# A change to a kernel

A Trainium2 kernel in Tile for eight cores. Each change is traced through the code before it is run; then its result is given, and at the end why.

## The inputs

From the reference program:

~~~python
D_MODEL = 1024
BATCH = 1
SEQ = 512
DEPTH = 2
GRID_W = 64
CTX_LEN = 256
N_MIXERS = 2
N_ATTN_LAYERS = (DEPTH + 1) // 2
N_SSM_LAYERS = DEPTH // 2
HEAD_DIM = 128
N_HEADS = D_MODEL // HEAD_DIM
N_KV_HEADS = 2
KV_REP = N_HEADS // N_KV_HEADS
Q_BLOCK = 128
ROPE_THETA = 10000.0
SSM_GROUP = 16
SSM_GROUPS = D_MODEL // SSM_GROUP
SSM_STATE = 64
STEP_MIN = 1e-3
STEP_MAX = 1e-1
D_FF = 2816
CONV_W = 3
N_MOD = 6
EPS = 1e-6
kernel_name = "hybrid_attn_s5_convffn_dit"
~~~

The reference program's inputs, by name, type and shape, before any split over the cores:

~~~text
x: bfloat16 [1, 512, 1024]
c: bfloat16 [1, 1024]
ctx: bfloat16 [1, 256, 1024]
c_ctx: bfloat16 [1024]
w_mod: bfloat16 [2, 1024, 6144]
b_mod: bfloat16 [2, 6144]
g_pre_mix: bfloat16 [2, 1024]
g_post_mix: bfloat16 [2, 1024]
g_pre_ffn: bfloat16 [2, 1024]
g_post_ffn: bfloat16 [2, 1024]
w_qkv: bfloat16 [1, 1024, 1536]
q_norm_g: bfloat16 [1, 128]
k_norm_g: bfloat16 [1, 128]
w_o: bfloat16 [1, 1024, 1024]
ssm_lambda_re: bfloat16 [1, 2, 64, 64]
ssm_lambda_im: bfloat16 [1, 2, 64, 64]
ssm_log_step: bfloat16 [1, 2, 64]
ssm_b_re: bfloat16 [1, 2, 64, 64, 16]
ssm_b_im: bfloat16 [1, 2, 64, 64, 16]
ssm_c_re: bfloat16 [1, 2, 64, 16, 64]
ssm_c_im: bfloat16 [1, 2, 64, 16, 64]
ssm_d: bfloat16 [1, 1024]
w_glu_a: bfloat16 [1, 1024, 1024]
w_glu_b: bfloat16 [1, 1024, 1024]
w_up: bfloat16 [2, 1024, 5632]
conv_w: bfloat16 [2, 3, 5632]
conv_b: bfloat16 [2, 5632]
w_down: bfloat16 [2, 2816, 1024]
~~~

## The kernel

This version passes the check below.

~~~python
import math
import numpy as np
import concourse.bass as bass
from concourse import mybir
F32 = mybir.dt.float32
F16 = mybir.dt.float16
BF = mybir.dt.bfloat16
I32 = mybir.dt.int32
ACT = mybir.ActivationFunctionType
ALU = mybir.AluOpType
AX = mybir.AxisListType
GROUPS = [list(range(8))]
CORES = ("core_a", "core_b", "hbm")
EPS = 1e-6
KT = 8
NCTX, NLAT = 32, 64
FW = (128, 128, 96)
CTX, LAT = 0, 1
NS = (NCTX, NLAT)
SPECIFIC = (ACT.Exp, ACT.Ln, ACT.Silu, ACT.Tanh, ACT.Sin)
def input_shard_spec():
    return {
        "c": (None, CORES),
        "c_ctx": (CORES,),
        "w_mod": (None, CORES, None),
        "w_down": (None, CORES, None),
        "ssm_lambda_re": (None, None, CORES, None),
        "ssm_lambda_im": (None, None, CORES, None),
        "ssm_log_step": (None, None, CORES),
        "ssm_b_re": (None, None, CORES, None, None),
        "ssm_b_im": (None, None, CORES, None, None),
        "ssm_c_re": (None, None, CORES, None, None),
        "ssm_c_im": (None, None, CORES, None, None),
        "ssm_d": (None, CORES),
    }
def _consts():
    f16 = np.float16
    ident = np.eye(128, dtype=f16)
    rot = np.zeros((128, 128), f16)
    for i in range(64):
        rot[i + 64, i] = -1
        rot[i, i + 64] = 1
    perm = np.zeros((128, 96), f16)
    for q in range(48):
        perm[q if q < 16 else 32 + q - 16, q] = 1
        perm[15 - q if q < 16 else 32 + 31 - (q - 16), 48 + q] = 1
    row = np.repeat(np.arange(8, dtype=np.float32), 64)
    col = np.tile(np.arange(64, dtype=np.float32), 8)
    freq = (np.float32(10000.0) ** (-np.arange(32, dtype=np.float32) / np.float32(32))).astype(np.float32)
    ang = np.concatenate([row[:, None] * freq, col[:, None] * freq], axis=-1).T
    cos = np.concatenate([np.cos(ang)] * 2, 0).astype(f16)
    sin = np.concatenate([np.sin(ang)] * 2, 0).astype(f16)
    c16 = np.concatenate([ident, rot, perm, cos, sin], axis=1)
    pf = np.concatenate([np.arange(18), 15 - np.arange(16), np.arange(48)])
    pb = np.concatenate([17 - np.arange(18), np.arange(16), np.arange(48)])
    c32 = np.concatenate([np.tile(pf[None], (64, 1)), np.tile(pb[None], (64, 1))]).astype(np.float32)
    return np.ascontiguousarray(c16), np.ascontiguousarray(c32)
class K:
    def __init__(self, tc, ins, out):
        self.tc, self.nc, self.ins, self.out = tc, tc.nc, ins, out
        self.phase = []
        self.pre = None
        self.uid = 0
        self.ut = {}
        self.L = None
    def nosync(self, inst, other):
        self.tc.add_manual_dep(
            inst.ins, other.ins.name,
            mybir.DependencyInfo(mybir.DependencyClass.NoSync, mybir.DependencyReason.DATA), reason="order")
    def sync(self, inst, other):
        self.tc.add_manual_dep(
            inst.ins, other.ins.name,
            mybir.DependencyInfo(mybir.DependencyClass.Sync, mybir.DependencyReason.DATA), reason="gate")
    def table(self, name):
        p = self.nc.scalar.preload_act_table_set(name)
        for i in self.phase:
            self.nosync(p, i)
        self.phase = []
        self.pre = p
    def act(self, out, in_, func, **kw):
        i = self.nc.scalar.activation(out, in_, func, **kw)
        if func in SPECIFIC:
            if self.pre is not None:
                self.nosync(i, self.pre)
            self.phase.append(i)
        return i
    def t(self, shape, dt, name, tag=None, pool=None, **kw):
        self.uid += 1
        pool = pool or self.sb
        return pool.tile(shape, dt, name=f"{name}_{self.uid}", tag=tag or f"{name}_{self.uid}", **kw)
    def rt(self, shape, dt, tag, pool=None):
        self.uid += 1
        return (pool or self.rot_pool).tile(shape, dt, name=f"{tag}_{self.uid}", tag=tag, bufs=2)
    def e2(self, shape, dt):
        self.uid += 1
        return self.E.tile(shape, dt, name=f"e2_{self.uid}", tag="e2", bufs=4)
    def ps(self):
        self.uid += 1
        return self.pp.tile([128, 512], F32, name=f"mm_{self.uid}", tag="mm", bufs=3)
    def ps2(self):
        self.uid += 1
        return self.pp.tile([128, 1024], F32, name=f"pair_{self.uid}", tag="pair", bufs=2)
    def psx(self):
        self.uid += 1
        return self.pp.tile([128, 512], F32, name=f"pre_{self.uid}", tag="pre", bufs=1)
    def fill(self, n):
        for _ in range(n):
            if next(self.gen, None) is None:
                break
    def coll(self, out, in_, kind, pat):
        with self.tc.collective(replica_groups=GROUPS, shared_outs=[out], sems=1) as cc:
            (r,) = cc.sems
            i = cc.remote_dma_broadcast_einops(out, in_, remote_sem=r, **{kind: pat})
            cc.wait_inc(r, i, acquire=[out])
    def allgather(self, out, in_):
        self.coll(out, in_, "repeat", "R p f -> S p R f")
    def alltoall(self, out, in_):
        self.coll(out, in_, "rearrange", "R p S f -> S p R f")
    def evac(self, i, out, in_):
        if i % 2 == 0:
            return self.nc.vector.tensor_copy(out, in_)
        return self.act(out, in_, ACT.Identity)
    def run(self):
        tc, nc = self.tc, self.nc
        with tc.sbuf_pool(name="sb", bufs=1) as self.sb, tc.sbuf_pool(name="rot", bufs=2) as self.rot_pool, \
                tc.psum_pool(name="pp", bufs=1) as self.pp:
          with tc.sbuf_pool(name="early", bufs=1) as self.E:
            self.setup()
            self.gen = self.ssm_gen()
            self.ssm_angles()
            self.mods()
            self.xnorm()
            self.qkv()
            self.attend()
            self.wo(CTX)
            self.wo(LAT)
          with tc.sbuf_pool(name="late", bufs=1, reuse_waits="tile") as self.L:
            self.mod_send(1, 0, 6, self.wm1)
            self.table("silu_and_others")
            self.ffn_up(0, CTX)
            self.ffn_up(0, LAT)
            self.mod_finish()
            self.table("natural_log_exp_and_others")
            self.ffn_down(0, CTX)
            self.ffn_down(0, LAT)
            self.fill(1000)
            for s in (CTX, LAT):
                self.ffn_end(0, s)
            self.table("silu_and_others")
            self.ssm()
            self.table("natural_log_exp_and_others")
            self.glu_end()
            self.table("silu_and_others")
            self.ffn_up(1, LAT)
            self.table("natural_log_exp_and_others")
            self.ffn_down(1, LAT)
            self.ffn_end(1, LAT)
    def load(self, out, in_, gate=None):
        d = self.nc.sync.dma_start(out=out, in_=in_)
        if gate is not None:
            self.sync(d, gate)
        return d
    def setup(self):
        nc, ins, t = self.nc, self.ins, self.t
        self.pid = pid = nc.sync.partition_id()
        n16, n32 = _consts()
        k16, k32 = nc.inline_tensor(n16, name="k16"), nc.inline_tensor(n32, name="k32")
        self.H = H = (slice(0, 64), slice(64, 128))
        self.lst = t([128, 8], BF, "lst")
        self.lam = t([128, 2, 8], BF, "lam")
        for d in range(2):
            self.load(self.lst[H[d], :], ins["ssm_log_step"][0][d:d + 1, :].to_broadcast([64, 8]))
        for i, nm in enumerate(("ssm_lambda_re", "ssm_lambda_im")):
            for d in range(2):
                self.load(self.lam[H[d], i, :], ins[nm][0][d].rearrange("g n -> n g"))
        self.c32 = t([128, n32.shape[1]], F32, "c32", pool=self.E)
        self.load(self.c32[:], k32[:])
        self.cvec = t([128, 2], BF, "cvec")
        self.load(self.cvec[:, 0:1], ins["c_ctx"].rearrange("(p f) -> p f", f=1))
        self.load(self.cvec[:, 1:2], ins["c"].rearrange("o (p f) -> p (o f)", f=1))
        wm0 = self.wm0 = t([128, 6144], BF, "wm0", tag="wm")
        self.load(wm0[:, 0:2048], ins["w_mod"][0][:, 0:2048])
        self.xt = []
        for i in range(6):
            x = t([128, 1024], BF, "xt", pool=self.E)
            src = ins["ctx"][0] if i < 2 else ins["x"][0]
            r = i if i < 2 else i - 2
            self.load(x[:], src[128 * r:128 * r + 128, :])
            self.xt.append(x)
            if i == 0:
                self.c16 = t([128, 352], F16, "c16")
                self.load(self.c16[:], k16[:, 0:352])
                vr1 = t([96, 128], BF, "vr1", pool=self.E)
                self.load(vr1[:], ins["b_mod"].rearrange("l (m p) -> (l m) p", p=128))
                vr2 = t([67, 128], BF, "vr2", pool=self.E)
                for j, nm in enumerate(("g_pre_mix", "g_post_mix", "g_pre_ffn", "g_post_ffn")):
                    self.load(vr2[16 * j:16 * j + 16, :], ins[nm].rearrange("l (k p) -> (l k) p", p=128))
                for j, nm in enumerate(("q_norm_g", "k_norm_g", "ssm_d")):
                    self.load(vr2[64 + j:65 + j, :], ins[nm][:, :])
        self.ident, self.rotm, self.perm = (self.c16[:, a:b] for a, b in ((0, 128), (128, 256), (256, 352)))
        self.rope = t([128, 1024], F16, "rope", pool=self.E)
        self.cos, self.sin = self.rope[:, 0:512], self.rope[:, 512:1024]
        self.k16 = k16
        self.ones = t([128, 128], BF, "ones")
        nc.vector.memset(self.ones[:], 1.0)
        self.eps = t([128, 2], F32, "eps")
        nc.vector.memset(self.eps[:, 0:1], EPS)
        nc.vector.memset(self.eps[:, 1:2], 4 * EPS)
        self.vr1, self.vr2 = vr1, vr2
    def columns(self):
        nc, t = self.nc, self.t
        self.bT = t([128, 2, 6, 8], F32, "bT")
        p = self.ps()
        nc.tensor.matmul(p[:, 0:96], lhsT=self.vr1[:], rhs=self.ident[0:96, 0:96], start=True, stop=True)
        nc.vector.tensor_copy(self.bT[:].rearrange("p l m k -> p (l m k)"), p[:, 0:96])
        self.gT = t([128, 67], F32, "gT")
        p = self.ps()
        nc.tensor.matmul(p[:, 0:67], lhsT=self.vr2[:], rhs=self.ident[0:67, 0:67], start=True, stop=True)
        nc.vector.tensor_copy(self.gT[:], p[:, 0:67])
        self.gq = t([128, 2], F32, "gq")
        nc.vector.tensor_scalar(self.gq[:, 0:1], self.gT[:, 64:65], 128 ** -0.5, None, ALU.mult)
        nc.vector.tensor_copy(self.gq[:, 1:2], self.gT[:, 65:66])
        self.gd = self.gT[:, 66:67]
    def g(self, kind, l):
        o = 16 * kind + 8 * l
        return self.gT[:, o:o + 8]
    def bulk(self, gate):
        nc, ins, t, pid, H = self.nc, self.ins, self.t, self.pid, self.H
        self.wqkv = t([128, KT, 3, 128], BF, "wqkv", tag="e6", pool=self.E)
        wq = ins["w_qkv"][0].rearrange("(k p) n -> p k n", p=128)
        kv = (pid // 4) * 128
        for i, o in ((1, kv + 1024), (0, pid * 128), (2, kv + 1280)):
            self.load(self.wqkv[:, :, i, :], wq[:, :, bass.ds(o, 128)], gate)
        self.load(self.rope[:], self.k16[:, 352:], gate)
        self.load(self.wm0[:, 2048:6144], ins["w_mod"][0][:, 2048:6144], gate)
        self.raw = t([128, 2, 8, 16], BF, "raw")
        self.crow = t([128, 2, 2, 64], BF, "crow")
        for i in range(2):
            for d in range(2):
                self.load(self.raw[H[d], i], ins[("ssm_b_re", "ssm_b_im")[i]][0][d].rearrange("g n c -> n g c"), gate)
                self.load(self.crow[:, i, d, :], ins[("ssm_c_re", "ssm_c_im")[i]][0][d].rearrange("g c n -> (g c) n"), gate)
        xo = t([96, 1024], BF, "xo", pool=self.E)
        self.xo = [xo[64:96, :], xo[0:64, :]]
        for s, nm in ((CTX, "ctx"), (LAT, "x")):
            self.load(self.xo[s], ins[nm][0][bass.ds(pid * NS[s], NS[s]), :], gate)
        self.wo_w = t([128, 8, 1024], BF, "wo", tag="w16")
        src = ins["w_o"][0].rearrange("(k p) n -> p k n", p=128)
        for h in range(2):
            self.load(self.wo_w[:, 4 * h:4 * h + 4], src[:, 4 * h:4 * h + 4], gate)
        self.vr3 = vr3 = t([48, 128], BF, "vr3", pool=self.E)
        nc.gpsimd.memset(vr3[:], 0.0)
        for h in range(2):
            for ft in range(3):
                o, b, w = pid * 352 + (2816 * h + 128 * ft), 24 * h + 8 * ft, FW[ft]
                self.load(vr3[b:b + 6, 0:w], ins["conv_w"].rearrange("l t f -> (l t) f")[:, bass.ds(o, w)], gate)
                self.load(vr3[b + 6:b + 8, 0:w], ins["conv_b"][:, bass.ds(o, w)], gate)
        self.wu, self.wd = [], []
        self.load_ffn(0, gate)
        self.wm1 = self.t([128, 6144], BF, "wm1", tag="wm")
        self.load(self.wm1[:], ins["w_mod"][1], gate)
    def load_ffn(self, l, gate):
        ins, t, pid = self.ins, self.t, self.pid
        wu = t([128, KT, 2, 352], BF, "wu", tag="wu")
        src = ins["w_up"][l].rearrange("(k p) n -> p k n", p=128)
        for h in (1, 0):
            self.load(wu[:, :, h, :], src[:, :, bass.ds(pid * 352 + 2816 * h, 352)], gate)
        wd = t([128, 3, 1024], BF, "wd", tag="wd")
        self.load(wd[:, 0:2, :], ins["w_down"][l][0:256, :].rearrange("(k p) n -> p k n", p=128), gate)
        self.load(wd[0:96, 2, :], ins["w_down"][l][256:352, :], gate)
        self.wu.append(wu)
        self.wd.append(wd)
    def conv_cols(self):
        nc = self.nc
        self.cv = self.t([128, 48], F32, "cv")
        p = self.psx()
        nc.tensor.matmul(p[:, 0:48], lhsT=self.vr3[:], rhs=self.ident[0:48, 0:48], start=True, stop=True)
        nc.vector.tensor_copy(self.cv[:], p[:, 0:48])
    def mods(self):
        nc, t = self.nc, self.t
        self.table("silu_and_others")
        silu = self.silu = t([128, 2], F16, "silu")
        self.act(silu[:], self.cvec[:], ACT.Silu)
        self.modT = t([128, 2, 2, 6, 8], F32, "modT")
        self.G, self.S, self.PM = {}, {}, {}
        self.bulk(self.mod_send(0, 0, 2, self.wm0))
    def mod_send(self, l, m0, m1, wm):
        nc, t = self.nc, self.t
        nm = m1 - m0
        p = self.psx()
        pv = p[:, 0:nm * 16].rearrange("p (c s) -> p c s", s=2)
        for c in range(nm * 8):
            o = (m0 * 8 + c) * 128
            nc.tensor.matmul(pv[:, c, :], lhsT=wm[:, o:o + 128], rhs=self.silu[:], start=True, stop=True)
        mine = t([128, 2, nm * 8], F32, "modp")
        cp = nc.vector.tensor_copy(mine[:], pv.rearrange("p c s -> p s c"))
        every = t([128, 8, 2 * nm * 8], F32, "mode", tag="mode")
        self.allgather(every[:], mine[:].rearrange("p s c -> p (s c)"))
        self.pend = (l, m0, m1, every)
        return cp
    def mod_finish(self):
        nc, t = self.nc, self.t
        l, m0, m1, every = self.pend
        nm = m1 - m0
        red = t([128, 2, nm, 8], F32, "modr")
        nc.vector.reduce_sum(red[:].rearrange("p s m k -> p (s m k)"), every[:].rearrange("p r f -> p f r"), axis=AX.X)
        for s in range(2):
            nc.vector.tensor_add(self.modT[:, l, s, m0:m1, :], red[:, s], self.bT[:, l, m0:m1, :])
        if m0 <= 1 < m1:
            self.pre_vec(l, 0)
        if m0 <= 4 < m1:
            self.pre_vec(l, 1)
        for i, m in ((0, 2), (1, 5)):
            if m0 <= m < m1:
                pm = self.PM[l, i] = t([128, 2, 8], F32, "PM")
                for s in range(2):
                    nc.vector.tensor_mul(pm[:, s], self.modT[:, l, s, m, :], self.g(1 + 2 * i, l))
    def pre_vec(self, l, i):
        nc = self.nc
        g = self.G[l, i] = self.t([128, 2, 8], F32, "G")
        for s in range(2):
            nc.vector.scalar_tensor_tensor(g[:, s], self.modT[:, l, s, 3 * i + 1, :], 1.0, self.g(2 * i, l), ALU.add, ALU.mult)
        self.S[l, i] = self.modT[:, l, :, 3 * i, :]
    def xnorm(self):
        nc, t = self.nc, self.t
        ss = t([128, 6], F32, "ss")
        for i in (0, 1, 2, 3, 4, 5):
            junk = self.e2([128, 1024], BF)
            if i in (0, 2):
                nc.vector.scalar_tensor_tensor(junk[:], self.xt[i][:], 1.0, self.xt[i][:], ALU.mult, ALU.mult, accum_out=ss[:, i:i + 1])
            else:
                self.act(junk[:], self.xt[i][:], ACT.Square, accum_out=ss[:, i:i + 1])
        self.ssm_sin()
        self.table("natural_log_exp_and_others")
        self.columns()
        rs = t([128, 6], F32, "rs")
        dg = t([128, 6, 128], F16, "dg", pool=self.E)
        for a, b in ((0, 2), (2, 6)):
            self.rsqrt(rs[:, a:b], ss[:, a:b], 1.0 / 1024)
            for i in range(a, b):
                nc.vector.tensor_scalar(dg[:, i, :], self.ident, rs[:, i:i + 1], None, ALU.mult)
        self.hT = [t([128, KT, 256], F16, "hTc", tag="ev0"), t([128, KT, 512], F16, "hTl", tag="ev1")]
        self.mod_finish()
        G, S = self.G[0, 0], self.S[0, 0]
        for s, tiles in ((CTX, (0, 1)), (LAT, (2, 3, 4, 5))):
            N = 128 * len(tiles)
            for k in range(KT):
                if k % 2 == 0:
                    p2 = self.ps2()
                p = p2[:, 512 * (k % 2):512 * (k % 2) + 512]
                for j, i in enumerate(tiles):
                    nc.tensor.matmul(p[:, 128 * j:128 * j + 128], lhsT=self.xt[i][:, 128 * k:128 * k + 128], rhs=dg[:, i, :], start=True, stop=True)
                o = self.hT[s][:, k, :]
                if k % 2:
                    self.act(o, p[:, 0:N], ACT.Identity, scale=G[:, s, k:k + 1], bias=S[:, s, k:k + 1])
                else:
                    nc.vector.tensor_scalar(o, p[:, 0:N], G[:, s, k:k + 1], S[:, s, k:k + 1], ALU.mult, ALU.add)
    def own_x(self):
        nc, t = self.nc, self.t
        self.x = []
        for s in range(2):
            n = NS[s]
            p = self.psx()
            for k in range(KT):
                nc.tensor.matmul(p[:, k * n:(k + 1) * n], lhsT=self.xo[s][:, 128 * k:128 * k + 128], rhs=self.ident[(64, 0)[s]:(64, 0)[s] + n, (64, 0)[s]:(64, 0)[s] + n], start=True, stop=True)
            x = t([128, KT * n], F32, "x0", tag="x%d" % s, bufs=2)
            nc.vector.tensor_copy(x[:], p[:, 0:KT * n])
            self.x.append(x)
    def rsqrt(self, out, in_, scale, eps=0):
        P = in_.shape[0]
        w = in_.shape[1]
        ln = self.e2([P, w], F32) if w >= 256 else self.rt([P, w], F32, "ln%d" % w)
        self.act(ln[:], in_, ACT.Ln, scale=scale, bias=self.eps[0:P, eps:eps + 1])
        return self.act(out, ln[:], ACT.Exp, scale=-0.5)
    def qkv(self):
        nc, t = self.nc, self.t
        self.qT, self.kT = [None, None], [None, None]
        self.v = t([128, 6, 128], BF, "v", pool=self.E)
        def proj(s, which, p):
            N = 8 * NS[s]
            for k in range(KT):
                nc.tensor.matmul(p[:, 0:N], lhsT=self.wqkv[:, k, which, :], rhs=self.hT[s][:, k, :], start=(k == 0), stop=(k == KT - 1))
        def values(tiles):
            p = self.ps()
            for j, i in enumerate(tiles):
                h, c = (self.hT[0], i) if i < 2 else (self.hT[1], i - 2)
                for k in range(KT):
                    nc.tensor.matmul(p[:, 128 * j:128 * j + 128], lhsT=h[:, k, 128 * c:128 * c + 128], rhs=self.wqkv[:, k, 2, :], start=(k == 0), stop=(k == KT - 1))
            self.act(self.v[:, tiles[0]:tiles[-1] + 1, :].rearrange("p a b -> p (a b)"), p[:, 0:128 * len(tiles)], ACT.Identity)
        def square(p):
            sq = self.rt([128, 512], BF, "sq", self.E)
            self.act(sq[:], p, ACT.Square)
            return sq
        def stat(sq):
            p2 = self.ps()
            nc.tensor.matmul(p2[:], lhsT=self.ones[:], rhs=sq[:], start=True, stop=True)
            rb = self.e2([128, 512], F32)
            self.rsqrt(rb[:], p2[:], 1.0 / 128)
            return rb
        def norm(p, which, rb, N):
            qn = t([128, N], F16, "qn", pool=self.E)
            nc.vector.scalar_tensor_tensor(qn[:], p, self.gq[:, which:which + 1], rb, ALU.mult, ALU.mult)
            return qn
        def rope(qn):
            p3 = self.ps()
            nc.tensor.matmul(p3[:], lhsT=self.rotm, rhs=qn[:], start=True, stop=True)
            a = self.rt([128, 512], F16, "ra", self.E)
            b = self.rt([128, 512], F16, "rbb", self.E)
            nc.vector.tensor_mul(a[:], qn[:], self.cos)
            nc.vector.tensor_mul(b[:], p3[:], self.sin)
            q = t([128, 512], F16, "qr", pool=self.E)
            nc.vector.tensor_add(q[:], a[:], b[:])
            return q
        pc, pl = self.ps2(), self.ps2()
        proj(CTX, 1, pc[:, 0:256])
        proj(CTX, 0, pc[:, 256:512])
        sc = square(pc[:, 0:512])
        proj(LAT, 1, pl[:, 0:512])
        sk = square(pl[:, 0:512])
        rc = stat(sc)
        proj(LAT, 0, pl[:, 512:1024])
        sq = square(pl[:, 512:1024])
        self.kT[CTX] = norm(pc[:, 0:256], 1, rc[:, 0:256], 256)
        self.qT[CTX] = norm(pc[:, 256:512], 0, rc[:, 256:512], 256)
        rk = stat(sk)
        kn = norm(pl[:, 0:512], 1, rk[:], 512)
        values((0, 1))
        rq = stat(sq)
        qn = norm(pl[:, 512:1024], 0, rq[:], 512)
        self.kT[LAT] = rope(kn)
        values((2, 3, 4, 5))
        self.qT[LAT] = rope(qn)
        self.mod_send(0, 2, 6, self.wm0)
        self.own_x()
    def attend(self):
        nc, t = self.nc, self.t
        send = [t([128, 8, n], BF, "os", pool=self.E) for n in NS]
        self.orecv = [t([128, 8, n], BF, "or") for n in NS]
        tiles = [(CTX, 0), (CTX, 1), (LAT, 0), (LAT, 1), (LAT, 2), (LAT, 3)]
        st = {}
        def scores(i):
            s, qt = tiles[i]
            q = self.qT[s][:, 128 * qt:128 * qt + 128]
            p = self.ps2()
            nc.tensor.matmul(p[:, 256:512], lhsT=q, rhs=self.kT[CTX][:], start=True, stop=True)
            e = 512
            if s == LAT:
                nc.tensor.matmul(p[:, 512:1024], lhsT=q, rhs=self.kT[LAT][:], start=True, stop=True)
                e = 1024
            m = self.rt([128, 3], F32, "mx", self.E)
            nc.vector.tensor_reduce(m[:, 0:1], p[:, 256:e], axis=AX.X, op=ALU.max, negate=True)
            pr = self.rt([128, 768], F16, "pr", self.E)
            self.act(pr[:, 0:e - 256], p[:, 256:e], ACT.Exp, bias=m[:, 0:1], accum_out=m[:, 1:2])
            st[i] = [pr, m, (e - 256) // 128]
        def turn(i):
            pr, m, nk = st[i]
            nc.vector.reciprocal(m[:, 2:3], m[:, 1:2])
            dg = self.rt([128, 128], F16, "dgp", self.E)
            nc.vector.tensor_scalar(dg[:], self.ident, m[:, 2:3], None, ALU.mult)
            pT = self.rt([128, 6, 128], F16, "pT", self.E)
            for a, b in ((0, 2), (2, 6)):
                if a >= nk:
                    break
                p = self.ps()
                for kt in range(a, b):
                    nc.tensor.matmul(p[:, 128 * (kt - a):128 * (kt - a) + 128], lhsT=pr[:, 128 * kt:128 * kt + 128], rhs=dg[:], start=True, stop=True)
                self.evac(0 if a == 0 else 1, pT[:, a:b, :].rearrange("p a b -> p (a b)"), p[:, 0:128 * (b - a)])
            st[i].append(pT)
        def mix(i):
            s, qt = tiles[i]
            n = NS[s]
            pT, nk = st[i][3], st[i][2]
            p = self.ps()
            for kt in range(nk):
                nc.tensor.matmul(p[:, 0:128], lhsT=self.v[:, kt, :], rhs=pT[:, kt, :], start=(kt == 0), stop=(kt == nk - 1))
            nd = 128 // n
            self.act(send[s][:, nd * qt:nd * qt + nd, :].rearrange("p a b -> p (a b)"), p[:, 0:128], ACT.Identity)
            if i in (1, 5):
                self.alltoall(self.orecv[s][:], send[s][:])
        for i in range(8):
            if i < 6:
                scores(i)
            if 1 <= i < 7:
                turn(i - 1)
            if i >= 2:
                mix(i - 2)
    def wo(self, s):
        nc = self.nc
        n = NS[s]
        p = self.ps()
        for m in range(8):
            for k in range(KT):
                nc.tensor.matmul(p[:, m * n:(m + 1) * n], lhsT=self.wo_w[:, k, 128 * m:128 * m + 128], rhs=self.orecv[s][:, k, :], start=(k == 0), stop=(k == KT - 1))
        if s == CTX:
            self.mod_finish()
            self.conv_cols()
            self.ev = [None, None]
        self.boundary(s, p[:, 0:8 * n], self.PM[0, 0], self.G[0, 1], self.S[0, 1], 0)
        self.gather_h(s)
    def stat(self, sq, n, eps=0):
        nc = self.nc
        p = self.ps()
        for k in range(KT):
            nc.tensor.matmul(p[:, 0:n], lhsT=self.ones[:], rhs=sq[:, k * n:(k + 1) * n], start=(k == 0), stop=(k == KT - 1))
        rb = self.rt([128, n], BF, "rstd%d" % n)
        self.rsqrt(rb[:], p[:, 0:n], 1.0 / 1024, eps)
        return rb
    def boundary(self, s, z, PM, G, S, eps):
        nc, t = self.nc, self.t
        n = NS[s]
        v3 = lambda a: a.rearrange("p (k n) -> p k n", n=n)
        bk = lambda a: a[:, s, :].unsqueeze(2).to_broadcast([128, KT, n])
        bt = lambda a: a.unsqueeze(1).to_broadcast([128, KT, n])
        sq = self.rt([128, KT * n], BF, "bsq%d" % n)
        self.act(sq[:], z, ACT.Square)
        rb = self.stat(sq, n, eps)
        zm = self.rt([128, KT * n], BF, "zm%d" % n)
        nc.vector.tensor_tensor(v3(zm[:]), v3(z), bk(PM), ALU.mult)
        nc.vector.tensor_tensor(v3(zm[:]), v3(zm[:]), bt(rb[:]), ALU.mult)
        xn = t([128, KT * n], F32, "xn", tag="x%d" % s, bufs=2)
        nc.vector.tensor_add(xn[:], self.x[s][:], zm[:])
        self.x[s] = xn
        if G is None:
            return
        sq2 = self.rt([128, KT * n], BF, "bsq%d" % n)
        self.act(sq2[:], xn[:], ACT.Square)
        rb2 = self.stat(sq2, n)
        xg = self.rt([128, KT * n], BF, "zm%d" % n)
        nc.vector.tensor_tensor(v3(xg[:]), v3(xn[:]), bk(G), ALU.mult)
        nc.vector.tensor_tensor(v3(xg[:]), v3(xg[:]), bt(rb2[:]), ALU.mult)
        self.h = t([128, KT, n], F16, "h", tag="h%d" % s, bufs=2)
        nc.vector.tensor_tensor(self.h[:], v3(xg[:]), bk(S), ALU.add)
    def gather_h(self, s):
        n = NS[s]
        ev = self.t([128, 8, KT * n], F16, "ev", tag="ev%d" % s)
        self.allgather(ev[:], self.h[:].rearrange("p k n -> p (k n)"))
        self.ev[s] = ev
    def ffn_up(self, l, s):
        nc, t = self.nc, self.t
        n = NS[s]
        N = 8 * n
        ev = self.ev[s][:].rearrange("p r (k n) -> p r k n", n=n)
        ut = self.ut[s] = t([128, 3, N], BF, "ut", tag="ut%d" % s)
        for ft in range(3):
            w = FW[ft]
            ys = []
            pair = self.ps2()
            for h in (1, 0):
                p = pair[:, 512 * h:512 * h + 512]
                for k in range(KT):
                    first = nc.tensor.matmul(p[0:w, 0:N].rearrange("p (r n) -> p r n", n=n), lhsT=self.wu[l][:, k, h, 128 * ft:128 * ft + w], rhs=ev[:, :, k, :], start=(k == 0), stop=(k == KT - 1))
                col = lambda tap: self.cv[0:w, 24 * h + 8 * ft + tap:24 * h + 8 * ft + tap + 1]
                y = self.rt([128, N], F32, "y%d" % h)
                self.act(y[0:w], p[0:w, 0:N], ACT.Identity, scale=col(3 * l + 1), bias=col(6 + l))
                nc.vector.scalar_tensor_tensor(y[0:w, 1:N], p[0:w, 0:N - 1], col(3 * l), y[0:w, 1:N], ALU.mult, ALU.add)
                nc.vector.scalar_tensor_tensor(y[0:w, 0:N - 1], p[0:w, 1:N], col(3 * l + 2), y[0:w, 0:N - 1], ALU.mult, ALU.add)
                ys.append(y)
            sl = self.rt([128, N], F32, "sl")
            self.act(sl[0:w], ys[0][0:w], ACT.Silu)
            nc.vector.tensor_mul(ut[0:w, ft, :], sl[0:w], ys[1][0:w])
            self.fill(1)
        if l == 0 and s == CTX:
            self.late_loads(first)
    def late_loads(self, gate):
        ins, t = self.ins, self.t
        self.wg = []
        for nm in ("w_glu_b", "w_glu_a"):
            w = t([128, 8, 1024], BF, "wg", **(dict(tag="w16") if nm == "w_glu_a" else dict(pool=self.L)))
            src = ins[nm][0].rearrange("(k p) n -> p k n", p=128)
            for h in range(2):
                self.load(w[:, 4 * h:4 * h + 4], src[:, 4 * h:4 * h + 4], gate)
            self.wg.insert(0, w)
    def ffn_down(self, l, s):
        nc, t = self.nc, self.t
        n = NS[s]
        N = 8 * n
        rec = []
        for half in range(2):
            send = t([128, 8, 4, n], BF, "ds", tag="ds", bufs=2, pool=self.L)
            recv = t([128, 8, 4 * n], BF, "dr", tag="dr%d" % s, bufs=2, pool=self.L)
            for mm in range(4):
                m = 4 * half + mm
                p = self.ps()
                for ft in range(3):
                    w = FW[ft]
                    nc.tensor.matmul(p[:, 0:N], lhsT=self.wd[l][0:w, ft, 128 * m:128 * m + 128], rhs=self.ut[s][0:w, ft, :], start=(ft == 0), stop=(ft == 2))
                self.evac(mm, send[:, :, mm, :], p[:, 0:N].rearrange("p (r n) -> p r n", n=n))
            self.alltoall(recv[:], send[:].rearrange("p r m n -> p r (m n)"))
            rec.append(recv)
        if l == 0 and s == CTX:
            self.rec = {}
        self.rec[s] = rec
    def ffn_end(self, l, s):
        nc, t = self.nc, self.t
        n = NS[s]
        p = self.ps()
        for half in range(2):
            for r in range(8):
                nc.tensor.matmul(p[:, half * 4 * n:(half + 1) * 4 * n], lhsT=self.ident, rhs=self.rec[s][half][:, r, :], start=(r == 0), stop=(r == 7))
        if l == 0:
            if s == CTX:
                self.u = []
            self.boundary(s, p[:, 0:8 * n], self.PM[0, 1], self.G[1, 0], self.S[1, 0], 0)
            u = t([128, 8, n], F16, "u", pool=self.L)
            self.alltoall(u[:], self.h[:])
            self.u.append(u)
            return
        self.boundary(s, p[:, 0:8 * n], self.PM[1, 1], None, None, 0)
        xb = self.rt([128, KT * n], BF, "bsq%d" % n)
        nc.vector.tensor_copy(xb[:], self.x[s][:])
        fin = self.rt([64, 1024], BF, "sl")
        for half in range(2):
            p = self.ps()
            for k in range(4):
                kk = 4 * half + k
                nc.tensor.matmul(p[0:64, 128 * k:128 * k + 128], lhsT=xb[:, kk * n:(kk + 1) * n], rhs=self.ident, start=True, stop=True)
            self.evac(half, fin[:, 512 * half:512 * half + 512], p[0:64, :])
        allx = t([64, 8, 1024], BF, "allx", tag="w16")
        self.allgather(allx[:], fin[:])
        nc.sync.dma_start(out=self.out[0].rearrange("(r t) d -> t r d", r=8), in_=allx[:])
    def ssm_angles(self):
        nc, t = self.nc, self.t
        V = nc.vector
        self.table("natural_log_exp_and_others")
        dt = t([128, 8], F32, "dt", pool=self.E)
        self.act(dt[:], self.lst[:], ACT.Exp)
        W = t([128, 3, 8], F32, "ssw", pool=self.E)
        V.tensor_mul(W[:, 0], self.lam[:, 0], dt[:])
        V.tensor_mul(W[:, 1], self.lam[:, 1], dt[:])
        self.reduce_angle(W[:, 1], W[:, 1], 8)
        V.tensor_scalar(W[:, 2], W[:, 1], 16.0, None, ALU.mult)
        self.reduce_angle(W[:, 2], W[:, 2], 8)
        b = lambda i, w: W[:, i].unsqueeze(2).to_broadcast([128, 8, w])
        c = lambda a, w: self.c32[:, a:a + w].unsqueeze(1).to_broadcast([128, 8, w])
        mag = self.mag = t([128, 8, 34], F32, "mag")
        V.tensor_tensor(mag[:], b(0, 34), c(0, 34), ALU.mult)
        self.act(mag[:], mag[:], ACT.Exp)
        ang = self.ang = t([128, 2, 8, 82], F32, "ang")
        V.tensor_tensor(ang[:, 0, :, 0:34], b(1, 34), c(0, 34), ALU.mult)
        V.tensor_tensor(ang[:, 0, :, 34:82], b(2, 48), c(34, 48), ALU.mult)
        V.tensor_scalar(ang[:, 1], ang[:, 0], math.pi / 2, None, ALU.add)
        f = ang[:].rearrange("p a b c -> p (a b c)")
        self.reduce_angle(f, f, f.shape[1])
    def ssm_sin(self):
        f = self.ang[:].rearrange("p a b c -> p (a b c)")
        self.act(f, f, ACT.Sin)
        self.S_rot, self.C_rot = self.ang[:, 0, :, 34:82], self.ang[:, 1, :, 34:82]
    def reduce_angle(self, out, in_, w):
        V = self.nc.vector
        k = self.t([128, w], F32, "rk", tag="e6", pool=self.E)
        kk = k[:]
        V.tensor_scalar(kk, in_, 1.0 / (2 * math.pi), 12582912.0, ALU.mult, ALU.add)
        V.tensor_scalar(kk, kk, 12582912.0, None, ALU.subtract)
        V.scalar_tensor_tensor(out, kk, -2 * math.pi, in_, ALU.mult, ALU.add)
        V.tensor_scalar(out, out, 3.1415925, -3.1415925, ALU.min, ALU.max)
    def ssm_gen(self):
        nc, t, H = self.nc, self.t, self.H
        V = nc.vector
        PW = t([128, 2, 8, 34], F32, "PW")
        pr, pi = PW[:, 0], PW[:, 1]
        V.tensor_mul(pr, self.mag[:], self.ang[:, 1, :, 0:34])
        V.tensor_mul(pi, self.mag[:], self.ang[:, 0, :, 0:34])
        yield 1
        D0 = self.D0 = t([128, 2, 2, 4, 48], F32, "D0")
        for d, i in ((0, 16), (1, 1)):
            for r in range(2):
                for b in range(2):
                    V.tensor_copy(D0[H[d], b, r], self.mag[H[d], 4 * b:4 * b + 4, i:i + 1].to_broadcast([64, 4, 48]))
        V.memset(D0[:].rearrange("p a b c d -> p (a b c) d")[:, :, 0:1], 0.0)
        yield 1
        f = t([128, 8, 8], F32, "ff")
        a_re, a_im, den, nr, fr, fi, t1, t2 = (f[:, i] for i in range(8))
        for d in range(2):
            V.tensor_copy(f[H[d], 0:2], PW[H[d], :, :, (1, 16)[d]])
        lre, lim = self.lam[:, 0], self.lam[:, 1]
        V.tensor_mul(t1, lre, lre)
        V.tensor_mul(t2, lim, lim)
        V.tensor_add(den, t1, t2)
        V.reciprocal(den, den)
        V.tensor_scalar(nr, a_re, -1.0, None, ALU.add)
        yield 1
        V.tensor_mul(t1, nr, lre)
        V.tensor_mul(t2, a_im, lim)
        V.tensor_add(fr, t1, t2)
        V.tensor_mul(fr, fr, den)
        V.tensor_mul(t1, a_im, lre)
        V.tensor_mul(t2, nr, lim)
        V.tensor_sub(fi, t1, t2)
        V.tensor_mul(fi, fi, den)
        yield 1
        raw = self.raw
        bx = self.rt([128, 2, 2, 8, 16], F32, "y0")
        BX = t([128, 2, 2, 8, 16], F16, "BX")
        for i, ff in enumerate((fr, fi)):
            for r in range(2):
                V.tensor_tensor(bx[:, i, r], raw[:, r], ff.unsqueeze(2).to_broadcast([128, 8, 16]), ALU.mult)
        V.tensor_sub(BX[:, 0, 0], bx[:, 0, 0], bx[:, 1, 1])
        V.tensor_add(BX[:, 0, 1], bx[:, 0, 1], bx[:, 1, 0])
        nc.gpsimd.tensor_copy(BX[:, 1, 1], BX[:, 0, 0])
        nc.gpsimd.tensor_scalar(BX[:, 1, 0], BX[:, 0, 1], -1.0, None, ALU.mult)
        CX = t([128, 2, 2, 8, 16], F16, "CX")
        p = self.psx()
        for r in range(2):
            nc.tensor.matmul(p[:, 128 * r:128 * r + 128], lhsT=self.crow[:, r].rearrange("p a b -> p (a b)"), rhs=self.ident, start=True, stop=True)
        for (i, r), q, sg in (((0, 0), 0, 1.0), ((0, 1), 1, -1.0), ((1, 0), 1, -1.0), ((1, 1), 0, -1.0)):
            self.act(CX[:, i, r].rearrange("p a b -> p (a b)"), p[:, 128 * q:128 * q + 128], ACT.Identity, scale=sg)
        yield 1
        Wc = self.Wc = t([128, 2, 8, 18, 16], F16, "Wc")
        WT = self.WT = t([128, 2, 8, 2, 128], F16, "WT")
        for b in range(4):
            gs = slice(2 * b, 2 * b + 2)
            pe = t([128, 2, 2, 34, 16], F16, "pe", tag="pe")
            for i in range(2):
                nc.gpsimd.tensor_copy(pe[:, i], PW[:, i, gs, :].unsqueeze(3).to_broadcast([128, 2, 34, 16]))
            yield 1
            for r in range(2):
                q1 = self.rt([128, 2, 18, 16], F16, "q1")
                q2 = self.rt([128, 2, 18, 16], F16, "q2")
                xb = lambda a: a[:, gs, :].unsqueeze(2).to_broadcast([128, 2, 18, 16])
                V.tensor_tensor(q1[:], xb(CX[:, 0, r]), pe[:, 0, :, 0:18, :], ALU.mult)
                yield 1
                V.tensor_tensor(q2[:], xb(CX[:, 1, r]), pe[:, 1, :, 0:18, :], ALU.mult)
                yield 1
                V.tensor_tensor(Wc[:, r, gs], q1[:], q2[:], ALU.add)
                yield 1
            for r in range(2):
                q1 = self.rt([128, 2, 18, 16], F16, "q1")
                q2 = self.rt([128, 2, 18, 16], F16, "q2")
                xb = lambda a: a[:, gs, :].unsqueeze(2).to_broadcast([128, 2, 16, 16])
                V.tensor_tensor(q1[:, :, 0:16], xb(BX[:, 0, r]), pe[:, 0, :, 18:34, :], ALU.mult)
                yield 1
                V.tensor_tensor(q2[:, :, 0:16], xb(BX[:, 1, r]), pe[:, 1, :, 18:34, :], ALU.mult)
                yield 1
                p = self.psx()
                for g in range(2):
                    for h in range(2):
                        for q, (st, sp) in ((q1, (True, False)), (q2, (False, True))):
                            nc.tensor.matmul(p[:, 128 * (2 * g + h):128 * (2 * g + h) + 128], lhsT=q[:, g, 8 * h:8 * h + 8, :].rearrange("p a b -> p (a b)"), rhs=self.ident, start=st, stop=sp)
                self.act(WT[:, r, gs].rearrange("p a b c -> p (a b c)"), p[:], ACT.Identity)
                yield 1
        while self.L is None:
            yield 1
        BZ = t([128, 2, 2, 8, 16], F16, "BZ", pool=self.L)
        nc.gpsimd.memset(BZ[:], 0.0)
        for d in range(2):
            nc.gpsimd.tensor_copy(BZ[H[d], d], BX[H[d], 0])
        Kall = t([16, 8, 496], F16, "Kall", pool=self.L)
        for g in range(8):
            p = self.psx()
            for lo, hi, terms in ((0, 240, ((1, 32),)), (240, 256, ((1, 272), (0, 0))), (256, 496, ((0, 16),))):
                mm = [(d, o, r) for d, o in terms for r in range(2)]
                for i, (d, o, r) in enumerate(mm):
                    nc.tensor.matmul(p[0:16, lo:hi], lhsT=BZ[:, d, r, g, :], rhs=Wc[:, r, g].rearrange("p a b -> p (a b)")[:, o:o + hi - lo], start=(i == 0), stop=(i == len(mm) - 1))
            self.act(Kall[:, g, :], p[0:16, 0:496], ACT.Identity)
            yield 1
        M = self.M = t([128, 2, 8, 256], F16, "M", pool=self.L)
        for j in range(16):
            self.load(M[(j % 8) * 16:(j % 8) * 16 + 16, j // 8], Kall[:, :, (15 - j) * 16:(15 - j) * 16 + 256])
    def ssm(self):
        nc, t, H = self.nc, self.t, self.H
        V = nc.vector
        uc, ul = (u[:].rearrange("p a b -> p (a b)") for u in self.u)
        U = t([64, 8, 16, 16], F16, "U", tag="dr1", bufs=2, pool=self.L)
        nc.gpsimd.memset(U[:], 0.0)
        e = 0
        for u, q in ((uc, slice(0, 16)), (ul, slice(32, 64))):
            u3 = u.rearrange("p (q j) -> p q j", j=16)
            for jb in range(4):
                p = self.ps()
                for jj in range(4):
                    last = nc.tensor.matmul(p[q, 128 * jj:128 * jj + 128], lhsT=u3[:, :, 4 * jb + jj], rhs=self.ident, start=True, stop=True)
                self.evac(e, U[q, :, 4 * jb:4 * jb + 4, :].rearrange("p g j c -> p j g c"), p[q].rearrange("p (j g c) -> p j g c", g=8, c=16))
                e += 1
        self.load_ffn(1, last)
        ub = t([128, 8, 2, 96], F16, "ub", tag="dr1", bufs=2, pool=self.L)
        for gb in range(4):
            p = self.ps()
            for gg in range(2):
                for h in range(2):
                    i = 2 * gg + h
                    nc.tensor.matmul(p[:, 96 * i:96 * i + 96], lhsT=U[:, 2 * gb + gg, 8 * h:8 * h + 8, :].rearrange("p a b -> p (a b)"), rhs=self.perm[0:64, :], start=True, stop=True)
            self.evac(gb, ub[:, 2 * gb:2 * gb + 2].rearrange("p a b c -> p (a b c)"), p[:, 0:384])
        Y = t([32, 16, 8, 16], BF, "Y", tag="ds", bufs=2, pool=self.L)
        St = t([128, 2, 8, 32], F16, "St", pool=self.L)
        for b in range(2):
            gs = slice(4 * b, 4 * b + 4)
            p = self.ps2()
            for g in range(4):
                for r in range(2):
                    for d in range(2):
                        for h in range(2):
                            o = 512 * r + 48 * g
                            nc.tensor.matmul(p[H[d], o:o + 48], lhsT=self.WT[:, r, 4 * b + g, h, 64 * d:64 * d + 64], rhs=ub[:, 4 * b + g, h, 48 * d:48 * d + 48], start=(h == 0), stop=(h == 1))
            v = p[:].rearrange("p (r x) -> p r x", r=2)[:, :, 0:192].rearrange("p r (g q) -> p r g q", q=48)
            rot = lambda a, lo, hi: a[:, gs, lo:hi]
            ga, gb_, gg_ = (self.rt([128, 2, 4, 48], F32, tg) for tg in ("y0", "y1", "sl"))
            for r in range(2):
                V.tensor_tensor(ga[:, r], v[:, r], rot(self.C_rot, 0, 48), ALU.mult)
                V.tensor_tensor(gb_[:, r], v[:, r], rot(self.S_rot, 0, 48), ALU.mult)
            V.tensor_add(gg_[:, 0], ga[:, 0], gb_[:, 1])
            V.tensor_sub(gg_[:, 1], ga[:, 1], gb_[:, 0])
            hs = self.rt([128, 2, 4, 48], F32, "hs", self.L)
            fl = lambda x: x.rearrange("p a b c -> p (a b c)")
            V.tensor_tensor_scan(fl(hs[:]), fl(self.D0[:, b]), fl(gg_[:]), 0.0, ALU.mult, ALU.add)
            ha, hb = (self.rt([128, 2, 4, 32], F32, "h%d" % i, self.L) for i in range(2))
            for r in range(2):
                V.tensor_tensor(ha[:, r], hs[:, r, :, 15:47], rot(self.C_rot, 15, 47), ALU.mult)
                nc.gpsimd.tensor_tensor(hb[:, r], hs[:, r, :, 15:47], rot(self.S_rot, 15, 47), ALU.mult)
            for d in range(2):
                o = lambda r: St[H[d], r, gs, :] if d == 0 else St[H[d], r, gs, ::-1]
                V.tensor_tensor(o(0), ha[H[d], 0], hb[H[d], 1], ALU.subtract)
                V.tensor_tensor(o(1), ha[H[d], 1], hb[H[d], 0], ALU.add)
        for gb in range(4):
            p = self.ps()
            for gg in range(2):
                g = 2 * gb + gg
                o = p[0:32, 256 * gg:256 * gg + 256]
                for h in range(2):
                    nc.tensor.matmul(o, lhsT=ub[:, g, h, 16:48], rhs=self.M[:, h, g, :], start=(h == 0), stop=False)
                for r in range(2):
                    nc.tensor.matmul(o, lhsT=St[:, r, g, :], rhs=self.Wc[:, r, g, 1:17, :].rearrange("p a b -> p (a b)"), start=False, stop=(r == 1))
            self.evac(gb, Y[:, :, 2 * gb:2 * gb + 2, :].rearrange("p j g c -> p g j c"), p[0:32, :].rearrange("p (g j c) -> p g j c", g=2, c=16))
        py = self.ps()
        for j in range(16):
            nc.tensor.matmul(py[:, 32 * j:32 * j + 32], lhsT=Y[:, j].rearrange("p g c -> p (g c)"), rhs=self.ident[0:32, 0:32], start=True, stop=True)
        yt = self.rt([128, 512], F32, "y0")
        V.scalar_tensor_tensor(yt[:].rearrange("p (q j) -> p q j", j=16), ul.rearrange("p (q j) -> p q j", j=16), self.gd, py[:].rearrange("p (j q) -> p q j", q=32), ALU.mult, ALU.add)
        y2 = self.rt([128, 512], F32, "y1")
        self.act(y2[:], yt[:], ACT.Square)
        V.tensor_scalar(y2[:], y2[:], 0.044715 * math.sqrt(2 / math.pi), math.sqrt(2 / math.pi), ALU.mult, ALU.add)
        V.tensor_mul(y2[:], y2[:], yt[:])
        self.act(y2[:], y2[:], ACT.Tanh)
        V.tensor_scalar(y2[:], y2[:], 0.5, 0.5, ALU.mult, ALU.add)
        gs = self.rt([128, 8, 64], BF, "bsq64")
        V.tensor_mul(gs[:].rearrange("p a b -> p (a b)"), y2[:], yt[:])
        gr = self.rt([128, 8, 64], BF, "zm64")
        self.alltoall(gr[:], gs[:])
        pa, pb = self.ps(), self.ps()
        for p, w in ((pb, self.wg[1]), (pa, self.wg[0])):
            for m in range(8):
                for k in range(KT):
                    nc.tensor.matmul(p[:, 64 * m:64 * m + 64], lhsT=w[:, k, 128 * m:128 * m + 128], rhs=gr[:, k, :], start=(k == 0), stop=(k == KT - 1))
        th = self.rt([128, 512], F32, "sl")
        self.act(th[:], pb[:], ACT.Tanh, scale=0.5)
        self.z2 = self.rt([128, 512], F32, "y1")
        V.scalar_tensor_tensor(self.z2[:], th[:], 1.0, pa[:], ALU.add, ALU.mult)
    def glu_end(self):
        self.boundary(LAT, self.z2[:], self.PM[1, 0], self.G[1, 1], self.S[1, 1], 1)
        self.gather_h(LAT)
def kernel(tc, ins, outs):
    K(tc, ins, outs[0]).run()
~~~

## The check

Each version is built for the chip and then run in the instruction-level simulator with its race detector on. The run must end, and the outputs must be finite and agree with the reference within bounds. A version can fail by a data race, a semaphore race, a deadlock, NaN or inf, wrong values, a read of memory that it has not written, or a refusal by the build. The simulator fills memory that was never written with NaN and refuses most reads of bytes that still belong to an earlier tile. Tile gives a tile its slot at its first write; tiles of one tag take their slots in the order in which the code first writes them, while other ready work may be reordered; a deadlock over slots is found when the kernel is built. The race detector takes semaphore waits and drains, with what follows from them, as order. Queue order serves between TensorE's matmuls and transposes, except in the row-tile case below; on another engine it does not order a compute instruction's write after an earlier compute instruction's read, whatever the distance. It also counts as data races, when nothing orders them, two engines on one PSUM bank and 32-partition quadrant, reads included; two matmuls from different row tiles of one tiling mode into one bank and quadrant; and two Pool instructions in which different Q7 cores both read or both write the same 16 partitions, the cores being counted from each operand's start partition. A wait on an engine's compute instruction covers its earlier compute instructions. Most reads of SBUF or PSUM bytes last written under another tensor's name are refused, padding included.

## Change 1, to the kernel above

~~~diff
--- before.py
+++ after.py
@@ -127,15 +127,17 @@
           with tc.sbuf_pool(name="early", bufs=1) as self.E:
             self.setup()
             self.gen = self.ssm_gen()
-            self.ssm_angles()
             self.mods()
             self.xnorm()
+            self.ssm_angles()
             self.qkv()
+            self.fill(100)
             self.attend()
             self.wo(CTX)
             self.wo(LAT)
           with tc.sbuf_pool(name="late", bufs=1, reuse_waits="tile") as self.L:
             self.mod_send(1, 0, 6, self.wm1)
+            self.toeplitz()
             self.table("silu_and_others")
             self.ffn_up(0, CTX)
             self.ffn_up(0, LAT)
@@ -143,7 +145,6 @@
             self.table("natural_log_exp_and_others")
             self.ffn_down(0, CTX)
             self.ffn_down(0, LAT)
-            self.fill(1000)
             for s in (CTX, LAT):
                 self.ffn_end(0, s)
             self.table("silu_and_others")
@@ -166,15 +167,6 @@
         n16, n32 = _consts()
         k16, k32 = nc.inline_tensor(n16, name="k16"), nc.inline_tensor(n32, name="k32")
         self.H = H = (slice(0, 64), slice(64, 128))
-        self.lst = t([128, 8], BF, "lst")
-        self.lam = t([128, 2, 8], BF, "lam")
-        for d in range(2):
-            self.load(self.lst[H[d], :], ins["ssm_log_step"][0][d:d + 1, :].to_broadcast([64, 8]))
-        for i, nm in enumerate(("ssm_lambda_re", "ssm_lambda_im")):
-            for d in range(2):
-                self.load(self.lam[H[d], i, :], ins[nm][0][d].rearrange("g n -> n g"))
-        self.c32 = t([128, n32.shape[1]], F32, "c32", pool=self.E)
-        self.load(self.c32[:], k32[:])
         self.cvec = t([128, 2], BF, "cvec")
         self.load(self.cvec[:, 0:1], ins["c_ctx"].rearrange("(p f) -> p f", f=1))
         self.load(self.cvec[:, 1:2], ins["c"].rearrange("o (p f) -> p (o f)", f=1))
@@ -197,6 +189,15 @@
                     self.load(vr2[16 * j:16 * j + 16, :], ins[nm].rearrange("l (k p) -> (l k) p", p=128))
                 for j, nm in enumerate(("q_norm_g", "k_norm_g", "ssm_d")):
                     self.load(vr2[64 + j:65 + j, :], ins[nm][:, :])
+        self.lst = t([128, 8], BF, "lst")
+        self.lam = t([128, 2, 8], BF, "lam")
+        for d in range(2):
+            self.load(self.lst[H[d], :], ins["ssm_log_step"][0][d:d + 1, :].to_broadcast([64, 8]))
+        for i, nm in enumerate(("ssm_lambda_re", "ssm_lambda_im")):
+            for d in range(2):
+                self.load(self.lam[H[d], i, :], ins[nm][0][d].rearrange("g n -> n g"))
+        self.c32 = t([128, n32.shape[1]], F32, "c32", pool=self.E)
+        self.load(self.c32[:], k32[:])
         self.ident, self.rotm, self.perm = (self.c16[:, a:b] for a, b in ((0, 128), (128, 256), (256, 352)))
         self.rope = t([128, 1024], F16, "rope", pool=self.E)
         self.cos, self.sin = self.rope[:, 0:512], self.rope[:, 512:1024]
@@ -329,7 +330,6 @@
                 nc.vector.scalar_tensor_tensor(junk[:], self.xt[i][:], 1.0, self.xt[i][:], ALU.mult, ALU.mult, accum_out=ss[:, i:i + 1])
             else:
                 self.act(junk[:], self.xt[i][:], ACT.Square, accum_out=ss[:, i:i + 1])
-        self.ssm_sin()
         self.table("natural_log_exp_and_others")
         self.columns()
         rs = t([128, 6], F32, "rs")
@@ -344,9 +344,7 @@
         for s, tiles in ((CTX, (0, 1)), (LAT, (2, 3, 4, 5))):
             N = 128 * len(tiles)
             for k in range(KT):
-                if k % 2 == 0:
-                    p2 = self.ps2()
-                p = p2[:, 512 * (k % 2):512 * (k % 2) + 512]
+                p = (self.ps() if k % 2 else self.ps2())[:, 0:512]
                 for j, i in enumerate(tiles):
                     nc.tensor.matmul(p[:, 128 * j:128 * j + 128], lhsT=self.xt[i][:, 128 * k:128 * k + 128], rhs=dg[:, i, :], start=True, stop=True)
                 o = self.hT[s][:, k, :]
@@ -557,7 +555,6 @@
             sl = self.rt([128, N], F32, "sl")
             self.act(sl[0:w], ys[0][0:w], ACT.Silu)
             nc.vector.tensor_mul(ut[0:w, ft, :], sl[0:w], ys[1][0:w])
-            self.fill(1)
         if l == 0 and s == CTX:
             self.late_loads(first)
     def late_loads(self, gate):
@@ -620,7 +617,6 @@
     def ssm_angles(self):
         nc, t = self.nc, self.t
         V = nc.vector
-        self.table("natural_log_exp_and_others")
         dt = t([128, 8], F32, "dt", pool=self.E)
         self.act(dt[:], self.lst[:], ACT.Exp)
         W = t([128, 3, 8], F32, "ssw", pool=self.E)
@@ -639,14 +635,16 @@
         V.tensor_tensor(ang[:, 0, :, 34:82], b(2, 48), c(34, 48), ALU.mult)
         V.tensor_scalar(ang[:, 1], ang[:, 0], math.pi / 2, None, ALU.add)
         f = ang[:].rearrange("p a b c -> p (a b c)")
-        self.reduce_angle(f, f, f.shape[1])
-    def ssm_sin(self):
-        f = self.ang[:].rearrange("p a b c -> p (a b c)")
+        for i in range(2):
+            a = f[:, 656 * i:656 * i + 656]
+            self.reduce_angle(a, a, 656)
+        self.table("silu_and_others")
         self.act(f, f, ACT.Sin)
+        self.table("natural_log_exp_and_others")
         self.S_rot, self.C_rot = self.ang[:, 0, :, 34:82], self.ang[:, 1, :, 34:82]
     def reduce_angle(self, out, in_, w):
         V = self.nc.vector
-        k = self.t([128, w], F32, "rk", tag="e6", pool=self.E)
+        k = self.rt([128, w], F32, "pe")
         kk = k[:]
         V.tensor_scalar(kk, in_, 1.0 / (2 * math.pi), 12582912.0, ALU.mult, ALU.add)
         V.tensor_scalar(kk, kk, 12582912.0, None, ALU.subtract)
@@ -708,7 +706,7 @@
         WT = self.WT = t([128, 2, 8, 2, 128], F16, "WT")
         for b in range(4):
             gs = slice(2 * b, 2 * b + 2)
-            pe = t([128, 2, 2, 34, 16], F16, "pe", tag="pe")
+            pe = self.rt([128, 2, 2, 34, 16], F16, "pe")
             for i in range(2):
                 nc.gpsimd.tensor_copy(pe[:, i], PW[:, i, gs, :].unsqueeze(3).to_broadcast([128, 2, 34, 16]))
             yield 1
@@ -737,13 +735,11 @@
                             nc.tensor.matmul(p[:, 128 * (2 * g + h):128 * (2 * g + h) + 128], lhsT=q[:, g, 8 * h:8 * h + 8, :].rearrange("p a b -> p (a b)"), rhs=self.ident, start=st, stop=sp)
                 self.act(WT[:, r, gs].rearrange("p a b c -> p (a b c)"), p[:], ACT.Identity)
                 yield 1
-        while self.L is None:
-            yield 1
-        BZ = t([128, 2, 2, 8, 16], F16, "BZ", pool=self.L)
+        BZ = t([128, 2, 2, 8, 16], F16, "BZ")
         nc.gpsimd.memset(BZ[:], 0.0)
         for d in range(2):
             nc.gpsimd.tensor_copy(BZ[H[d], d], BX[H[d], 0])
-        Kall = t([16, 8, 496], F16, "Kall", pool=self.L)
+        Kall = self.Kall = t([16, 8, 496], F16, "Kall")
         for g in range(8):
             p = self.psx()
             for lo, hi, terms in ((0, 240, ((1, 32),)), (240, 256, ((1, 272), (0, 0))), (256, 496, ((0, 16),))):
@@ -752,15 +748,16 @@
                     nc.tensor.matmul(p[0:16, lo:hi], lhsT=BZ[:, d, r, g, :], rhs=Wc[:, r, g].rearrange("p a b -> p (a b)")[:, o:o + hi - lo], start=(i == 0), stop=(i == len(mm) - 1))
             self.act(Kall[:, g, :], p[0:16, 0:496], ACT.Identity)
             yield 1
-        M = self.M = t([128, 2, 8, 256], F16, "M", pool=self.L)
+    def toeplitz(self):
+        M = self.M = self.t([128, 2, 8, 256], F16, "M", pool=self.L)
         for j in range(16):
-            self.load(M[(j % 8) * 16:(j % 8) * 16 + 16, j // 8], Kall[:, :, (15 - j) * 16:(15 - j) * 16 + 256])
+            self.load(M[(j % 8) * 16:(j % 8) * 16 + 16, j // 8], self.Kall[:, :, (15 - j) * 16:(15 - j) * 16 + 256])
     def ssm(self):
         nc, t, H = self.nc, self.t, self.H
         V = nc.vector
         uc, ul = (u[:].rearrange("p a b -> p (a b)") for u in self.u)
         U = t([64, 8, 16, 16], F16, "U", tag="dr1", bufs=2, pool=self.L)
-        nc.gpsimd.memset(U[:], 0.0)
+        V.memset(U[:], 0.0)
         e = 0
         for u, q in ((uc, slice(0, 16)), (ul, slice(32, 64))):
             u3 = u.rearrange("p (q j) -> p q j", j=16)
~~~

### Trace

1. The diff, hunk by hunk.
- `run`: `ssm_angles` moves after `xnorm`; `fill(100)` follows `qkv`; `toeplitz` follows `mod_send(1, 0, 6, ...)`; `fill(1000)` goes.
- `setup`: the loads of `lst`, `lam`, `c32` move behind the `xt` loads.
- `xnorm`: the `ssm_sin` call goes; odd `k` uses a `mm` bank, even `k` the first half of a `pair` tile.
- `ffn_up`: `fill(1)` goes.
- `ssm_angles`: its opening `table` goes; angles are reduced in two halves of 656; the Sin and two `table` calls come inside.
- `reduce_angle`: `rk` moves from tag `e6` (pool E) to rotating tag `pe`, two slots.
- `ssm_gen`: `pe` joins that tag; `BZ` and `Kall` move from pool L to `sb`; the wait for `self.L` goes.
- `toeplitz`: the sixteen `M` loads, from `self.Kall`.
- `ssm`: the memset of `U` goes from GpSimd to VectorE.

2. Does every name exist before use? `H` and `k32` are set above the moved block in `setup`. `ssm_gen` is only created early; its body runs at the first `next`, in `fill(100)`. By then `mag` and `ang` come from `ssm_angles`, and `raw` and `crow` from `bulk`, called in `mods`. `S_rot` and `C_rot` are set after the Sin. Every name precedes its use.

3. Does `fill(100)` exhaust the generator? It yields 5 times before the loop over `b`. Each trip yields 1 for `pe`, 6 for `Wc`, 6 for `WT`: 13, so 52 over four. The `Kall` loop adds 8, total 65. The 66th `next` runs off the end and returns None, and the loop breaks. All of `Kall[:, 0..7, :]` is written before `toeplitz` is issued.

4. Are the halves right? `ang` is `[128, 2, 8, 82]`, 1312 values flat. The slices are 0:656 and 656:1312: sine angles, then the copies shifted by pi/2. The shift is written before either is reduced, and the Sin reads all 1312 within ±3.1415925. No element is left out.

5. Can the activation tables go wrong? The order is: `silu_and_others` in `mods`, then Silu; natural-log in `xnorm`, with the edge from Silu. The xnorm Ln/Exp and the two Exps of `ssm_angles` hang on that preload and enter `phase`. The new `table("silu_and_others")` takes edges from all of them; Sin takes an edge from it; the next natural-log table takes an edge from Sin, and the Ln/Exp of `qkv` hang on that. `phase` is non-empty at each switch, so the chain is complete. Sin ran under the same set name before, with a preload in front of it. The set is right for every specific function, and the edges form no cycle, since `qkv` feeds nothing in `ssm_angles`.

6. Can tag `pe` deadlock or give stale bytes? First writes run `rk` widths 8, 8, 656, 656, then four `pe` tiles. The third `rk` needs the first released; its last reader is the `scalar_tensor_tensor` of the first call, which depends on nothing later. The first `pe` takes the first slot after the third `rk`, the fourth `pe` the other slot after the second `pe`. `pe[:, 0]` and `pe[:, 1]` are written in full before `q1` and `q2` read them. The writer is GpSimd and the earlier user VectorE: a cross-engine dependency through the slot, which Tile makes a wait. The slot holds the larger, 2*2*34*16*2 = 4352 bytes, against 2624. No cycle and no foreign bytes.

7. PSUM: `pair` 2 slots x 2 banks, `mm` 3, `pre` 1, eight in all, as declared. In `xnorm`, `k = 0` takes a `pair` tile and `k = 1` a `mm` tile. Of each, one bank is written at 128-column steps up to 512 and read by one engine: VectorE for even, ScalarE for odd. Separate tiles that are live together never share a bank. The `pre` bank passes through `mod_send`, `own_x`, the generator, `conv_cols`, each evacuated before the next.

8. Does anything in the sync queue block itself? The SSM loads now sit after the `xt` loads and before `bulk`, ungated. `wqkv` is the only user of `e6` left, so its load waits for no `rk`. `wm1` waits for `wm0`'s readers in `mod_send(0, 2, 6, ...)`; these need only loads issued earlier. `toeplitz` comes after; its `M` tile waits for E tiles on the same bytes, whose readers in `attend` and `wo` need no later load. The queue drains.

9. Space, in bytes per partition, 32-byte padding. The Trainium skill's SBUF page gives 224 KiB less 16 KiB scratch, about 208 KiB.
- `sb`: `wm` 12288, `w16` 16384, `wu` 11264, `wd` 6144, `ev0`/`ev1` 12288, `x` 6144, `h` 3072, `ut` 4608, `or` 1536, `mode` 3072, `ang` 5248, `mag` 1088, `PW` 2176, `D0` 3072, `BX`/`CX` 2048, `Wc` 9216, `WT` 8192, and 6176 of small tiles make 114016. With `BZ` 1024 and `Kall` 7936: 122976.
- `rot`: 24320 plus `pe` 8704 = 33024.
- E: `xt` 12288, `e2` 8192, `e6` 6144, `ra`/`rbb` 4096, `qn`, `pr`, `pT` 3072 each, `rope`, `xo`, `sq`, `qr` 2048 each, `dg`, `v`, `os` 1536 each, others 1824+: in all 54560.
- Early: 210560, about 2,300 free.
- L: `wg` 16384, `ds` 8192, `dr1` 8192, `M` 8192, `dr0` 4096, `h0`/`h1` 4096, `hs` 3072, `u` 1536, `St` 1024 = 54784. Late: 210784, about 2,000 free.
Both fit, narrowly.

10. `BZ` and the Pool cores: the memset starts at partition 0 and the copy for `d = 1` at partition 64, so different cores write partitions 64 to 127. The skill's GPSIMD page says successive Pool instructions are no barrier between cores. Here the copy overwrites bytes of the memset, a tracked write-after-write on one tile, for which Tile places the semaphore wait. The move to `sb` removes no such edge.

11. `V.memset(U[:], 0.0)` writes SBUF fp16 on 64 partitions, legal for VectorE. It takes a `dr1` slot last read by TensorE and waits for it. The `evac` writes on VectorE and ScalarE overlap the zeroed bytes and depend on it; rows 16 to 31 stay zero for the `perm` matmul. `M`: `j` = 0, 7, 15 write partitions 0, 112, 112 in halves 0, 0, 1, with source starts 240, 128, 0; 240+256 = 496 ends exactly at the row. All 128 partitions of both halves get written.

12. No fault stands. The riskiest change is the growth of about 13 KiB held beside pool E, which the byte sums leave about 2 KiB under the limit; the riskiest access is `M` reading `Kall`, closed by the 65 yields under `fill(100)`. The forecast is a pass, with the narrow space margin as the main doubt.

Verdict before the run: it passes the check (chance of passing: 79 in 100).

### Result

The version passed the check.

## Why change 1 passed

A near version deadlocked:

~~~text
concourse.bass_interp.DeadlockException: Deadlock detected!
Tile rk_70_359 (needed by I-360, InstTensorScalarPtr from kernel.py::647) is waiting for a slot of tag 'e6' of pool 'early' (bufs=1); all of that tag's slots are held by wqkv_23_182.
If the tiles on a line above must be live at the same time, raise bufs= for their tag or give some of them another tag.
Core 0, ins I-361, InstTensorScalarPtr from kernel.py::648 deadlocked waiting for instruction I-360, InstTensorScalarPtr from kernel.py::647 to complete in instruction I-361
[cut]
~~~

From that version to this one:

~~~diff
--- before.py
+++ after.py
@@ -636,5 +636,7 @@
         V.tensor_scalar(ang[:, 1], ang[:, 0], math.pi / 2, None, ALU.add)
         f = ang[:].rearrange("p a b c -> p (a b c)")
-        self.reduce_angle(f, f, f.shape[1])
+        for i in range(2):
+            a = f[:, 656 * i:656 * i + 656]
+            self.reduce_angle(a, a, 656)
         self.table("silu_and_others")
         self.act(f, f, ACT.Sin)
@@ -643,5 +645,5 @@
     def reduce_angle(self, out, in_, w):
         V = self.nc.vector
-        k = self.t([128, w], F32, "rk", tag="e6", pool=self.E)
+        k = self.rt([128, w], F32, "pe")
         kk = k[:]
         V.tensor_scalar(kk, in_, 1.0 / (2 * math.pi), 12582912.0, ALU.mult, ALU.add)
~~~

The move puts `self.ssm_angles()` after `self.mods()`, whose `bulk` gives `wqkv` tag `e6`, pool E, one slot. Formerly every `rk` tile was written before `wqkv`, so the order of the calls protected that shared tag. After the move, `rk` in `e6` would have to wait until the last reader of `wqkv` in `qkv` is done.

The near version kept `tag="e6"`, and its message names the holder: `rk_70_359` waits for a slot "held by wqkv_23_182". The message does not print the other half of the cycle. Likely it runs through `qkv`: its Ln and Exp hang on the natural-log preload, which follows Sin, which follows `rk`. The `mm` tile of `rope(kn)` is first written from `kn`, which needs such an Ln and Exp, and the `mm` tile of `values((2, 3, 4, 5))`, which reads `wqkv`, comes behind it in the tag's order of first writes.

`k = self.rt([128, w], F32, "pe")` removes the wait. The tag has two slots, first written by the `rk` tiles and then by the four `pe` tiles, and each `rk` is last read inside its own `reduce_angle` call. The rule, that tiles of one tag take slots in the order of their first writes, comes from the check's text. The build and simulator pass settle nothing about the chip, which was not run.

The trace in hindsight. The forecast was right. Step 6 decided it: it ordered the first writes of tag `pe` and found the last reader of the first `rk` inside its call. Step 8 adds that `wqkv` is alone in `e6`, but tests only whether its load waits for `rk`; the near version failed in the other direction, `rk` waiting for `wqkv`. Step 5 supplies the chain from Sin to the Ln and Exp of `qkv`.

The 65 yields recount, as do the space totals of 210560 and 210784 bytes, which leave about 2,300 and about 2,000 of about 208 KiB. The pass settles the doubt in step 12 about the narrow space. No step rested on left-out lines.

To carry over. When a block of code is moved past another user of a one-slot tag, check which tile is now written first there, and whether that tile's last readers depend on the moved block, through activation-table order or PSUM slots as well.
